# A change to a kernel

A Trainium2 kernel in Tile for eight cores. Each change is traced through the code before it is run; then its result is given, and at the end why.

## The inputs

From the reference program:

~~~python
D_MODEL = 1024
BATCH = 1
SEQ = 512
DEPTH = 1
GRID_W = 64
CTX_LEN = 256
F32 = jnp.float32
NORM_EPS = 1e-6
HG_HEADS = 4
HG_HEAD_DIM = 128
HG_WIDTH = HG_HEADS * HG_HEAD_DIM
HG_CHUNK = 32
HG_EXP_CLIP = 30.0
AT_HEADS = 8
AT_KV_HEADS = 2
AT_HEAD_DIM = 64
AT_GROUP = AT_HEADS // AT_KV_HEADS
AT_Q_BLOCK = 128
ROPE_THETA = 10000.0
HY_WIDTH = 512
HY_EMB_DIM = 33
HY_BANDS = (HY_EMB_DIM - 1) // 2
HY_FILTER_WIDTH = 64
HY_INNER = 2
HY_FAST_DECAY = 0.3
HY_SLOW_DECAY = 1.5
HY_TARGET = 1e-2
D_FF = 2816
SPLIT_SIZES = (HG_WIDTH, HG_WIDTH, HG_WIDTH, HG_WIDTH, HG_WIDTH,
               AT_HEADS * AT_HEAD_DIM, AT_KV_HEADS * AT_HEAD_DIM, AT_KV_HEADS * AT_HEAD_DIM,
               3 * HY_WIDTH, 3 * D_MODEL)
D_IN = sum(SPLIT_SIZES)
SPLIT_POINTS = tuple(sum(SPLIT_SIZES[:i + 1]) for i in range(len(SPLIT_SIZES) - 1))
kernel_name = "hybrid_dit_hgrn2_gqa_hyena_ctxprefix"
~~~

The reference program's inputs, by name, type and shape, before any split over the cores:

~~~text
x: bfloat16 [1, 512, 1024]
c: bfloat16 [1, 1024]
ctx: bfloat16 [1, 256, 1024]
c_ctx: bfloat16 [1024]
w_ada: bfloat16 [1, 1024, 6144]
b_ada: bfloat16 [1, 6144]
g_pre_mix: bfloat16 [1, 1024]
g_post_mix: bfloat16 [1, 1024]
g_pre_ffn: bfloat16 [1, 1024]
g_post_ffn: bfloat16 [1, 1024]
w_in: bfloat16 [1, 1024, 7936]
hg_lower_bounds: bfloat16 [1, 2, 512]
hg_norm: bfloat16 [1, 128]
q_norm: bfloat16 [1, 64]
k_norm: bfloat16 [1, 64]
hy_conv_w: bfloat16 [1, 3, 1536]
hy_conv_b: bfloat16 [1, 1536]
hy_w1: bfloat16 [1, 33, 64]
hy_b1: bfloat16 [1, 64]
hy_wi: bfloat16 [1, 2, 64, 64]
hy_bi: bfloat16 [1, 2, 64]
hy_freq: bfloat16 [1, 64]
hy_w_last: bfloat16 [1, 64, 1024]
hy_bias: bfloat16 [1, 512]
w_oa: bfloat16 [1, 512, 1024]
w_ob: bfloat16 [1, 512, 1024]
w_oc: bfloat16 [1, 512, 1024]
w_out: bfloat16 [1, 1024, 1024]
w_up: bfloat16 [1, 1024, 5632]
ffn_conv_w: bfloat16 [1, 3, 5632]
ffn_conv_b: bfloat16 [1, 5632]
w_down: bfloat16 [1, 2816, 1024]
~~~

## The kernel

This version passes the check below. Parts that the changes do not touch are left out, as marked.

~~~python
import math
import ml_dtypes
import numpy as np
import concourse.bass as bass
from concourse import mybir
F32 = mybir.dt.float32
BF = mybir.dt.bfloat16
U8 = mybir.dt.uint8
AF = mybir.ActivationFunctionType
OP = mybir.AluOpType
GROUPS = [list(range(8))]
EPS = 1e-6
L = 512
ds = bass.ds
def input_shard_spec():
    c8 = ("core_a", "core_b", "hbm")
    return {
        "w_oa": (None, None, c8),
        "w_ob": (None, None, c8),
        "w_oc": (None, None, c8),
        "w_down": (None, c8, None),
    }
def _tables():
# ... lines 24 to 41 left out
    dft = np.stack([np.cos(ang), np.sin(ang)], axis=1)
# ... lines 43 to 45 left out
    col = np.tile(np.arange(64), rows).astype(np.float32)
# ... lines 47 to 89 left out
def kernel(tc, ins, outs, dbg=None):
    nc = tc.nc
    T = {k: nc.inline_tensor(v, name="tab_" + k) for k, v in _tables().items()}
# ... lines 93 to 101 left out
    ):
        def S(name, shape, dt=BF):
            return sb.tile(list(shape), dt, name=name)
        def temps(tag, bufs):
            return lambda name, shape, dt=BF: wk.tile(list(shape), dt, name=name, tag=tag, bufs=bufs)
        VH, VT, VY = temps("th", 4), temps("ta", 5), temps("ty", 4)
        def banks(tag, bufs):
            return lambda shape, dt=F32: psp.tile(list(shape), dt, name=tag, tag=tag, bufs=bufs)
        PA, PS, PC = banks("pa", 2), banks("ps", 2), banks("pc", 2)
        PB = lambda shape, dt=F32: PS([128, 1024], F32)
        def gather(dst, src_, stream, whole=None):
            with tc.collective(
                replica_groups=GROUPS, shared_outs=[dst if whole is None else whole], sems=1, stream=stream
            ) as cc:
                n = cc.remote_dma_broadcast_einops(dst, src_, remote_sem=cc.sems[0], repeat="R p f -> S p R f")
                cc.wait_inc(cc.sems[0], n, acquire=[dst if whole is None else whole])
        def dump(name, ap):
            if dbg is not None:
                dbg(nc, name, ap)
        ident = S("ident", [128, 128])
        VA = S("VA", [16, 128])
        VB = S("VB", [10, 128])
        VB2 = S("VB2", [28, 128])
        vh = S("vh", [128, 28], F32)
        VC = S("VC", [4, 64])
        VC2 = S("VC2", [17, 64])
        VD = S("VD", [8, 384])
# ... lines 129 to 135 left out
        wxv = S("wxv", [128, 8, 128])
# ... lines 137 to 143 left out
        cf = S("cf", [128, 12 + 128], F32)
        wl = S("wl", [64, 2, 64])
        decay = S("decay", [128, 4, 64], F32)
        cb = S("cb", [128, 512 + 1024])
        dft = S("dft", [128, 4, 2, L])
# ... lines 149 to 161 left out
        def load(out_, in_, lag=2):
            d = sp.dma_start(out=out_, in_=in_)
            if len(big) >= lag:
                tc.add_manual_dep(
                    d.ins,
                    big[-lag].ins.name,
                    mybir.DependencyInfo(mybir.DependencyClass.Sync, mybir.DependencyReason.DATA),
                    reason="few loads in flight",
                )
            big.append(d)
# ... lines 172 to 187 left out
        def win(out_, col, n):
            load(out_, w_in[:, :, ds(col, n)])
# ... lines 190 to 222 left out
        win(wxv[:, :, 0:64], pid * 64 + 3840, 64)
        win(wxv[:, :, 64:128], pid * 64 + 4352, 64)
        for g in range(3):
            win(wg[:, :, g, :], pid * 128 + 4864 + 1024 * g, 128)
# ... lines 227 to 250 left out
        dve.memset(epst[:], EPS)
        PSc = S("PSc", [128, 4, 257], F32)
        pe_ = PSc[:].rearrange("p (a b) c -> p a b c", b=2)
        dve.memset(pe_[:, :, 0, 256:257], 1.0)
        dve.memset(pe_[:, :, 1, 0:1], 1.0)
        zero1 = S("zero1", [128, 1], F32)
        dve.memset(zero1[:], 0.0)
        perm = cb[:, 0:512].rearrange("p (a b) -> p a b", a=4)
        sel = cb[:, 512:1536].rearrange("p (j g b) -> p j g b", j=2, g=4)
        quarter = S("quarter", [128, 4, 128])
        pool.memset(quarter[:], 0.0)
        for g in range(4):
            pool.memset(quarter[:, g, 32 * g : 32 * g + 32], 1.0)
        gate = [None]
        inphase = []
        def order(inst, after):
            tc.add_manual_dep(
                inst.ins,
                after.ins.name,
                mybir.DependencyInfo(mybir.DependencyClass.NoSync, mybir.DependencyReason.DATA),
                reason="table",
            )
        def phase(setname):
            g = act.preload_act_table_set(setname)
            for i_ in inphase:
                order(g, i_)
            inphase.clear()
            inphase.append(g)
            gate[0] = g
        def ACT(*a, **k):
            r = act.activation(*a, **k)
            if gate[0] is not None:
                order(r, gate[0])
            inphase.append(r)
            return r
        def sigmoids(f, k, z):
            n_ = z.shape[-1]
            t_ = wk.tile([128, 2, 256], F32, name="tnh", tag="ty", bufs=4)
            tv_ = t_[:] if len(z.shape) == 3 else t_[:, 0, :]
            ACT(tv_, z, AF.Tanh, scale=0.5)
            dve.tensor_scalar(f, tv_, 0.5, 0.5, OP.mult, OP.add)
            act.activation(k, tv_, AF.Identity, bias=half[:], scale=-0.5)
        def rstd_from(out_ap, in_ap, n):
            ACT(out_ap, in_ap, AF.Ln, bias=epst[0 : out_ap.shape[0], :], scale=1.0 / n)
            ACT(out_ap, out_ap, AF.Exp, scale=-0.5)
        gate[0] = g0
        inphase.append(g0)
        with tc.high_priority():
# ... lines 299 to 313 left out
            for g in range(2):
# ... lines 315 to 320 left out
                else:
                    act.copy(xt[:, g], b[:])
            def xgather(g):
                gather(xa[:, g].rearrange("p r k t -> p r (k t)"), xt[:, g].rearrange("p k t -> p (k t)"), "x%d" % g, xa[:, g])
            xgather(0)
        with tc.high_priority():
            bk = PA([128, 16], BF)
            pe.transpose(bk[:], VA[:], ident[0:16, 0:16])
            src = S("src", [128, 8, 2])
            ACT(src[:].rearrange("p k s -> p s k"), bk[:].rearrange("p (s k) -> p s k", s=2), AF.Silu)
            bk = PA([128, 10], BF)
            pe.transpose(bk[:], VB[:, :], ident[0:10, 0:10])
            vb = S("vb", [128, 10], F32)
            dve.tensor_copy(vb[:], bk[:])
            b = PA([128, 4])
            for j in range(2):
                for k in range(8):
# ... lines 338 to 341 left out
            modi = dve.tensor_tensor(
                mod[:],
                b[:].rearrange("p (j s) -> p j s", s=2),
                vb[:, 8:10].unsqueeze(2).to_broadcast([128, 2, 2]),
                OP.add,
            )
            mall = S("mall", [128, 16, 2], F32)
            gather(mall[:].rearrange("p (r j) s -> p r (j s)", r=8), mod[:].rearrange("p j s -> p (j s)"), "ada", mall[:])
        modp = S("modp", [128, 4], F32)
        pi = pool.tensor_copy(modp[:], mod[:].rearrange("p j s -> p (j s)"))
        with tc.high_priority(), tc.issue_after(pi.ins):
            xgather(1)
        gs1 = S("gs1", [128, 8, 2], F32)
        with tc.high_priority():
            dve.scalar_tensor_tensor(
                gs1[:], mall[:, 8:16, :], 1.0, vb[:, 0:8].unsqueeze(2).to_broadcast([128, 8, 2]), OP.add, OP.mult
            )
            hx = S("hx", [128, 8, 768])
            for k in range(8):
                xk = xa[:, k // 4, :, k % 4, :]
                lastd = dve.tensor_scalar(
                    hx[:, k, 0:512].rearrange("p (r t) -> p r t", r=8),
                    xk[:, :, 0:64],
                    gs1[:, k, 0:1],
                    mall[:, k, 0:1],
                    OP.mult,
                    OP.add,
                )
                xc_ = hx[:, k, 512:768].rearrange("p (r t) -> p r t", r=8)
                if k % 2:
                    act.activation(xc_, xk[:, :, 64:96], AF.Identity, bias=mall[:, k, 1:2], scale=gs1[:, k, 1:2])
                else:
                    pool.tensor_scalar(xc_, xk[:, :, 64:96], gs1[:, k, 1:2], mall[:, k, 1:2], OP.mult, OP.add)
        dump("hx", hx[:])
        def proj(out_ap, lhs, rhs):
            for k in range(8):
                pe.matmul(out_ap, lhs(k), rhs(k), start=k == 0, stop=k == 7)
        own = lambda k: hx[:, k, ds(th * 256, 256)]
        oth = lambda k: hx[:, k, ds(256 - th * 256, 256)]
        ctxr = lambda k: hx[:, k, 512:768]
        allx = lambda k: hx[:, k, 0:512]
        bk = PC([128, 4], BF)
        order(pe.transpose(bk[0:64, 0:4], VC[:, :], ident[0:4, 0:4]), lastm)
        vc = S("vc", [64, 4], F32)
        order(dve.tensor_copy(vc[:], bk[0:64, 0:4]), modi)
        frs = S("frs", [64, 1], F32)
        dve.tensor_scalar(frs[:], vc[:, 3:4], 1.0 / (2 * math.pi), None, OP.mult)
        order(dve.tensor_copy(hw1[:], hw1b[:]), modi)
        order(dve.tensor_copy(hwi[:], hwib[:]), modi)
        MAGIC = 12582912.0
        hall = S("hall", [64, 8, 64])
        curs = [zT[:]]
        def fstep(j):
            cur = curs[0]
            b = PC([64, 64])
            pe.matmul(b[:], hw1[:] if j == 0 else hwi[:, j - 1, :], cur, start=True, stop=True)
            y = wk.tile([64, 64], F32, name="fy", tag="fy", bufs=2)
            yi = dve.tensor_scalar(y[:], b[:], vc[:, j : j + 1], frs[:], OP.add, OP.mult)
            kf = wk.tile([64, 64], F32, name="fk", tag="fk", bufs=1)
            dve.tensor_scalar(kf[:], y[:], MAGIC, MAGIC, OP.add, OP.subtract)
            dve.tensor_tensor(y[:], y[:], kf[:], OP.subtract)
            h_ = S("fh%d" % j, [64, 64], F32 if j < 2 else BF)
            ACT(h_[:], y[:], AF.Sin, scale=2 * math.pi * (1 - 1e-6))
            curs[0] = h_[:]
            if j == 2:
                gather(hall[:], curs[0], "filt")
        for j in range(3):
            fstep(j)
# ... lines 410 to 412 left out
        def alt(tile_ap, m, lo, hi, slot_stride=256):
            base = tile_ap[:, 0, lo:hi]
            return bass.AP(
                base.tensor, base.offset, [list(base.ap[0]), [2 * m, (hi - lo) // (2 * m)], [slot_stride + m, 2], [1, m]]
            )
        b = PA([128, 2, 256])
        for g in range(2):
            proj(b[:, g, :], lambda k: w5[:, k, 1 + g, :], own)
        sigmoids(Tf[:], Kt[:], b[:])
        b = PC([128, 2, 256])
        for g in range(2):
            proj(b[:, g, :], lambda k: w5[:, k, 1 + g, :], ctxr)
        fc = VH("fc", [128, 2, 256], F32)
        kc = VH("kc", [128, 2, 256], F32)
        sigmoids(fc[:], kc[:], b[:])
        bq = PA([128, 256])
        proj(bq[:], lambda k: w5[:, k, 0, :], own)
        q0 = S("q0", [128, 256])
        dve.tensor_copy(q0[:], bq[:])
        dve.tensor_tensor(Qt[:, 0, :], bq[:], Tf[:, 1, :], OP.mult)
        dve.tensor_tensor(Qt[:, 1, :], bq[:], Tf[:, 0, :], OP.mult)
        K0 = S("K0", [128, 256])
        dve.tensor_tensor(K0[:], Kt[:, 0, :], Kt[:, 1, :], OP.add)
        AT = S("AT", [128, 6, 256])
        atdiag = bass.AP(AT[:].tensor, AT[:].offset, [list(AT[:].ap[0]), [384, 2], [1, 128]])
        b = PA([128, 2, 128])
        for c in range(2):
            pe.matmul(b[:, c, :], K0[:, c * 128 : c * 128 + 128], q0[:, c * 128 : c * 128 + 128], start=True, stop=True)
        dve.tensor_copy(atdiag, b[:])
        Tms = [Tf]
        def level(l):
            Tm = Tms[0]
            m = 1 << l
            nb = 256 // m
            if l < 7:
                b = PA([128, 2, 128])
                for c in range(2):
                    for e in range(2):
                        pe.matmul(
                            b[:, c, :].rearrange("p (a e m) -> p a e m", e=2, m=m)[:, :, e, :],
                            Kt[:, 1 - e, c * 128 : c * 128 + 128],
                            Qt[:, e, c * 128 : c * 128 + 128].rearrange("p (a e m) -> p a e m", e=2, m=m)[:, :, e, :],
                            start=True,
                            stop=True,
                        )
            else:
                b = PA([128, 2, 128])
                pe.matmul(b[:, 0, :], Kt[:, 0, 0:128], Qt[:, 1, 128:256], start=True, stop=True)
                pe.matmul(b[:, 1, :], Kt[:, 1, 128:256], Qt[:, 0, 0:128], start=True, stop=True)
            kv = alt(Kt[:], m, 0, 256)
            qv = alt(Qt[:], m, 0, 256)
            t0 = Tm[:, 0, 0:1]
            pstep = list(t0.ap[0])
            kt_in = bass.AP(t0.tensor, t0.offset + 1, [pstep, [2, nb // 2], [nb - 1, 2], [0, m]])
            qt_in = bass.AP(t0.tensor, t0.offset + nb + 1, [pstep, [2, nb // 2], [-nb - 1, 2], [0, m]])
            dve.tensor_tensor(qv, qv, qt_in, OP.mult)
            if l < 7:
                pool.tensor_tensor(kv, kv, kt_in, OP.mult)
                dve.copy_predicated(
                    atdiag, mask[:, l, :].unsqueeze(1).to_broadcast([128, 2, 128]), b[:]
                )
                Tn = S("T%d" % (l + 1), [128, 2, nb // 2], F32)
                tv = Tm[:].rearrange("p s (a e) -> p s a e", e=2)
                dve.tensor_tensor(Tn[:], tv[:, :, :, 0], tv[:, :, :, 1], OP.mult)
                Tms[0] = Tn
            else:
                act.copy(AT[:, 0, 128:256], b[:, 0, :])
                act.copy(AT[:, 1, 0:128], b[:, 1, :])
        level(0)
        b = PC([128, 256])
        proj(b[:], lambda k: w5[:, k, ds(2 - th, 1), :].rearrange("p a c -> p (a c)"), oth)
        fo = VH("fo", [128, 256], F32)
        ko = VH("ko", [128, 256], F32)
# ... lines 486 to 504 left out
        t1 = PS([128, 2, 512])
# ... lines 506 to 515 left out
        v2 = S("v2", [128, 15], F32)
        wx0 = S("wx0", [128, 5], F32)
        act.copy(v2[:], bk[:, 0:15])
        act.copy(wx0[:], bt[:])
        hyd, qn, kn = (v2[:, i : i + 1] for i in (12, 13, 14))
        kn8 = S("kn8", [128, 1], F32)
        act.mul(kn8[:], kn, 0.125)
        proj(bkx, lambda k: wkx[:, k, :], allx)
        level(1)
        proj(bqa, lambda k: w5[:, k, 4, :], own)
        proj(bkc, lambda k: wkx[:, k, 0:64], ctxr)
        level(2)
        bz = PC([128, 256])
        proj(bz[:], lambda k: w5[:, k, 3, :], own)
        zs = S("zs", [128, 256], F32)
        ACT(zs[:], bz[:], AF.Silu)
# ... lines 532 to 535 left out
        act.mul(kz[:, 0:512], bkx[0:64, :], kn8[0:64, :])
        z0 = S("z0", [128, 514])
        h2_ = slice(64, 128)
        dve.memset(z0[h2_, 0:514:513], 0.0)
        dve.tensor_copy(z0[h2_, 1:513], bkx[h2_, :])
        sqq = VT("sqq", [128, 256])
        sqk = VT("sqk", [64, 768])
        act.activation(sqq[:], bqa, AF.Square)
        act.activation(sqk[:, 0:512], bkx[0:64, :], AF.Square)
        act.mul(kz[:, 512:768], bkc, kn8[0:64, :])
        act.activation(sqk[:, 512:768], bkc, AF.Square)
        qzr = VT("qzr", [128, 2, 256])
        for s in range(2):
            dve.tensor_tensor(qzr[:, s, :], qz[:], ropeq[:, s, :], OP.mult)
        kzr = VT("kzr", [64, 2, 512])
        for s in range(2):
            dve.tensor_tensor(kzr[:, s, :], kz[:, 0:512], ropek[:, s, :], OP.mult)
        level(3)
        vall = S("vall", [128, 6, 192])
        def vt(i2):
            b = PC([128, 2, 192])
            for i in range(2):
                t0 = (i2 * 2 + i) * 128
                for k in range(8):
                    pe.matmul(b[:, i, :], hx[:, k, t0 : t0 + 128], wv[:, k, :], start=k == 0, stop=k == 7)
            act.copy(vall[:, 2 * i2 : 2 * i2 + 2, :], b[:])
        vt(0)
        level(4)
        bsq = t2[:, 1, 0:256]
        pe.matmul(bsq, bones[:], sqq[:], start=True, stop=True)
        t3 = PS([128, 1024])
        pe.matmul(t3[:, 0:512], ones[0:64, :], sqk[:, 0:512], start=True, stop=True)
        pe.matmul(t3[:, 512:768], ones[0:64, :], sqk[:, 512:768], start=True, stop=True)
        rq = VT("rq", [128, 256], F32)
        rk = S("rk", [128, 768], F32)
        rstd_from(rq[:], bsq, 64)
        rstd_from(rk[:], t3[:, 0:768], 64)
        vt(1)
        level(5)
        t4 = PS([128, 2, 512])
        for s in range(2):
            pe.matmul(t4[:, 0, 0:256], perm[:, s, :], qzr[:, s, :], start=s == 0, stop=s == 1)
        qrT = S("qrT", [128, 256])
        dve.tensor_tensor(qrT[:], t4[:, 0, 0:256], rq[:], OP.mult)
        krT = S("krT", [128, 768])
        t5 = PS([128, 1024])
        for s in range(2):
            pe.matmul(t5[:, 0:512], perm[0:64, 2 + s, :], kzr[:, s, :], start=s == 0, stop=s == 1)
        pe.matmul(t5[:, 512:768], perm[0:64, 2, :], kz[:, 512:768], start=True, stop=True)
        dve.tensor_tensor(krT[:], t5[:, 0:768], rk[:], OP.mult)
        vt(2)
        vtok = vall[:, :, 0:128]
        zb = zero1[:].to_broadcast([128, 256])
        def scan_suffix(slot, f):
            dve.tensor_tensor_scan(PSc[:, slot, 0:256][:, ::-1], f[:, ::-1], zb, 1.0, OP.mult, OP.add)
        def scan_prefix(slot, f):
            dve.tensor_tensor_scan(PSc[:, slot, 1:257], f, zb, 1.0, OP.mult, OP.add)
        scan_suffix(0, fc[:, 0, :])
        scan_prefix(1, fc[:, 1, :])
        scan_suffix(2, fo[:])
        scan_prefix(3, fo[:])
        Kc = S("Kc", [128, 2, 256])
        Ko = S("Ko", [128, 2, 256])
        pool.tensor_tensor(Kc[:, 0, :], kc[:, 0, :], PSc[:, 0, 1:257], OP.mult)
        pool.tensor_tensor(Kc[:, 1, :], kc[:, 1, :], PSc[:, 1, 0:256], OP.mult)
        pool.tensor_tensor(Ko[:, 0, :], ko[:], PSc[:, 2, 1:257], OP.mult)
        pool.tensor_tensor(Ko[:, 1, :], ko[:], PSc[:, 3, 0:256], OP.mult)
        cq = S("cq", [128, 2], F32)
        dve.scalar_tensor_tensor(
            cq[:], tht[:, ::-1], PSc[:, 2, 0:1], tht[:], OP.mult, OP.add
        )
        level(6)
        b = PC([128, 4, 128])
        for i in range(4):
            pe.matmul(b[:, i, :], hall[:, 2 * i : 2 * i + 2, :].rearrange("a r t -> a (r t)"), wl[:].rearrange("a g c -> a (g c)"), start=True, stop=True)
        hf = VY("hf", [128, 4, 2, 64], F32)
        for g in range(2):
            dve.tensor_tensor(hf[:, :, g, :], b[:, :, g * 64 : g * 64 + 64], decay[:], OP.mult)
        hsd = S("hsd", [128, 4, 2, 64])
        dve.tensor_tensor(hsd[:, :, 0, :], hf[:, :, 0, :], hf[:, :, 1, :], OP.add)
        dve.tensor_tensor(hsd[:, :, 1, :], hf[:, :, 0, :], hf[:, :, 1, :], OP.subtract)
        kr_ = S("kfr", [128, 4, 64], F32)
        ki_ = S("kfi", [128, 2, 4, 64], F32)
        level(7)
        mneg = S("mneg", [128, 4], F32)
        psm = S("psm", [128, 4], F32)
        PT = S("PT", [128, 4, 6, 128])
        pbf = [VT("pbf", [128, 768]) for t in range(4)]
        bm = S("bm", [128, 256])
        stiles = {}
        def score(t):
            i, j = t // 2, t % 2
            hp = slice(64 * j, 64 * j + 64)
            st = PS([128, 1024])
            lhs = qrT[hp, i * 128 : i * 128 + 128]
            pe.matmul(st[:, 0:512], lhs, krT[hp, 0:512], start=True, stop=True)
            pe.matmul(st[:, 512:768], lhs, krT[hp, 512:768], start=True, stop=True)
            stiles[t] = st
        def soft(t):
            st = stiles[t]
            dve.reduce_max(mneg[:, t : t + 1], st[:, 0:768], axis=mybir.AxisListType.X, negate=True)
            ACT(pbf[t][:], st[:, 0:768], AF.Exp, bias=mneg[:, t : t + 1], accum_out=psm[:, t : t + 1])
            dve.reciprocal(psm[:, t : t + 1], psm[:, t : t + 1])
        def ptr(t):
            i, j = t // 2, t % 2
            b = PA([128, 6, 128], BF)
            for c in range(6):
                pe.transpose(b[:, c, :], pbf[t][:, c * 128 : c * 128 + 128], ident[:])
            if t % 2:
                act.copy(PT[:, t], b[:])
            else:
                dve.tensor_copy(PT[:, t], b[:])
        pvs = {}
        def pv(t):
            b = PA([128, 64])
            for c in range(6):
                pe.matmul(b[:], PT[:, t, c, :], vall[:, c, 128:192], start=c == 0, stop=c == 5)
            ob = wk.tile([128, 64], BF, name="ob", tag="ob", bufs=4)
            dve.tensor_scalar(ob[:], b[:], psm[:, t : t + 1], None, OP.mult)
            pvs[t] = ob
        gz = S("gz", [128, 3, 512])
        gt = gz
        def gate_z(g):
            b = PC([128, 512])
            proj(b[:], lambda k: wg[:, k, g, :], allx)
            act.copy(gz[:, g, :], b[:])
        dgx = S("dgx", [128, 3, 128])
        dg0 = S("dg0", [128, 3, 64])
        for t_ in range(3):
            dve.tensor_scalar(dgx[:, t_, :], ident[:], wx0[:, t_ : t_ + 1], None, OP.mult)
            dve.tensor_scalar(dg0[h2_, t_, :], ident[h2_, 64:128], v2[h2_, 3 * t_ : 3 * t_ + 1], None, OP.mult)
        zx = S("zx", [128, 514])
        dve.memset(zx[:, 0:514:513], 0.0)
        score(0)
        score(1)
        Qc = S("Qc", [128, 2, 256])
        for s in range(2):
            dve.tensor_scalar(Qc[:, s, :], Qt[:, s, :], cq[:, s : s + 1], None, OP.mult)
        b = PA([128, 2, 256])
        for c in range(2):
            pe.matmul(
                b[:, c, :],
                Ko[:, ds(1 - th, 1), c * 128 : c * 128 + 128].rearrange("p a c -> p (a c)"),
                Qt[:, ds(th, 1), :].rearrange("p a c -> p (a c)"),
                start=True,
                stop=True,
            )
        act.copy(AT[:, 2:4, :], b[:])
        b = PA([128, 2, 256])
        for c in range(2):
            pe.matmul(b[:, c, :], Kc[:, 0, c * 128 : c * 128 + 128], Qc[:, 1, :], start=True, stop=False)
            pe.matmul(b[:, c, :], Kc[:, 1, c * 128 : c * 128 + 128], Qc[:, 0, :], start=False, stop=True)
        dve.tensor_copy(AT[:, 4:6, :], b[:])
        dump("AT", AT[:])
        bxv = PC([128, 512])
        proj(bxv[:], lambda k: wxv[:, k, :], allx)
        act.copy(zx[:, 1:513], bxv[:])
        soft(0)
        def kd(ft):
            b = PC([128, 2, 128])
            for cs in range(2):
                for i in range(4):
                    pe.matmul(
                        b[:, cs, :],
                        dft[:, i, cs, ft * 128 : ft * 128 + 128],
                        hsd[:, i, :, :].rearrange("p g c -> p (g c)"),
                        start=i == 0,
                        stop=i == 3,
                    )
            t1 = wk.tile([128, 2, 64], F32, name="kt", tag="kt", bufs=2)
            act.activation(t1[:, 0, :], b[:, 1, 0:64], AF.Copy, scale=cf[:, 4 + ft : 5 + ft])
            act.activation(t1[:, 1, :], b[:, 1, 64:128], AF.Copy, scale=cf[:, 8 + ft : 9 + ft])
            dve.scalar_tensor_tensor(
                kr_[:, ft, :], b[:, 0, 0:64], cf[:, ft : ft + 1], t1[:, 0, :], OP.mult, OP.add
            )
            dve.scalar_tensor_tensor(
                ki_[:, 0, ft, :], b[:, 0, 64:128], cf[:, 4 + ft : 5 + ft], t1[:, 1, :], OP.mult, OP.add
            )
        bo = PA([128, 256])
        for n_, c in enumerate((0, 1, 2, 3, 4, 5)):
            if c < 2:
                lhs = vtok[:, ds(th * 2 + c, 1), :].rearrange("p a c -> p (a c)")
            elif c < 4:
                lhs = vtok[:, ds(2 - th * 2 + (c - 2), 1), :].rearrange("p a c -> p (a c)")
            else:
                lhs = vtok[:, c, :]
            pe.matmul(bo[:], lhs, AT[:, c, :], start=n_ == 0, stop=n_ == 5)
        sqo = VH("sqo", [128, 256])
        act.activation(sqo[:], bo[:], AF.Square)
        b = PA([128, 256])
        pe.matmul(b[:], ones[:], sqo[:], start=True, stop=True)
        rso = VH("rso", [128, 256], F32)
        rstd_from(rso[:], b[:], 128)
        og = VH("og", [128, 256], F32)
        dve.scalar_tensor_tensor(og[:], bo[:], wx0[:, 4:5], zs[:], OP.mult, OP.mult)
        am = S("am", [128, 256])
        dve.tensor_tensor(am[:], og[:], rso[:], OP.mult)
        dump("am", am[:])
        c_all = S("c_all", [128, 8, 256])
        a_all = ada1
        b_all = S("b_all", [128, 8, 256])
        gather(a_all[:], am[:], "a")
        kd(0)
        soft(1)
        b = PC([128, 512])
        for t_ in range(3):
            pe.matmul(b[:], dgx[:, t_, :], zx[:, t_ : t_ + 512], start=t_ == 0, stop=t_ == 2)
        cvx = VY("cvx", [64, 512], F32)
        act.activation(cvx[:], b[0:64, :], AF.Identity, bias=wx0[0:64, 3:4])
        u = S("u", [64, 512])
        dve.scalar_tensor_tensor(u[:], b[64:128, :], wx0[64:128, 3:4], cvx[:], OP.add, OP.mult)
        ptr(0)
        pv(0)
        score(2)
        kd(1)
        b = PC([128, 4, 64], BF)
        for i in range(4):
            pe.transpose(b[:, i, :], u[:, i * 128 : i * 128 + 128], ident[0:64, 0:64])
        uT = S("uT", [128, 4, 64])
        act.copy(uT[:], b[:])
        ptr(1)
        pv(1)
        score(3)
        soft(2)
        b = PC([64, 512])
        for t_ in range(3):
            pe.matmul(b[:], dg0[h2_, t_, :], z0[h2_, t_ : t_ + 512], start=t_ == 0, stop=t_ == 2)
        cv0 = S("cv0", [64, 512], F32)
        act.activation(cv0[:], b[:], AF.Identity, bias=v2[0:64, 9:10])
        kd(2)
        kd(3)
        dve.tensor_scalar(ki_[:, 1], ki_[:, 0], -1.0, None, OP.mult)
        bU = PC([128, 2, 4, 64])
        for ft in range(4):
            for cs in range(2):
                for i in range(4):
                    pe.matmul(
                        bU[:, cs, ft, :],
                        dft[:, i, cs, ft * 128 : ft * 128 + 128],
                        uT[:, i, :],
                        start=i == 0,
                        stop=i == 3,
                    )
        y1 = VY("y1", [128, 2, 4, 64], F32)
        y2 = VY("y2", [128, 2, 4, 64], F32)
        dve.tensor_tensor(y1[:], bU[:], kr_[:].unsqueeze(1).to_broadcast([128, 2, 4, 64]), OP.mult)
        dve.tensor_tensor(y2[:, 0], bU[:, 1], ki_[:, 0], OP.mult)
        dve.tensor_tensor(y2[:, 1], bU[:, 0], ki_[:, 1], OP.mult)
        Y = S("Y", [128, 2, 4, 64])
        dve.tensor_tensor(Y[:], y1[:], y2[:], OP.add)
        soft(3)
        ptr(2)
        pv(2)
        gate_z(0)
        ptr(3)
        pv(3)
        b = PA([128, 256], BF)
        for t in range(4):
            j, i = t % 2, t // 2
            pe.transpose(b[64 * j : 64 * j + 64, i * 128 : i * 128 + 128], pvs[t][:], ident[:])
        act.copy(bm[:], b[:])
        dump("bm", bm[:])
        gather(b_all[:], bm[:], "b")
        by = PC([64, 512])
        for cs in range(2):
            for ft in range(4):
                pe.matmul(by[:], Y[:, cs, ft, :], dft[:, ft, cs, :], start=cs == 0 and ft == 0, stop=cs == 1 and ft == 3)
        ct = VY("ct", [128, 256], F32)
        cm = S("cm", [128, 256])
        for h in range(2):
            hp, ht = slice(64 * h, 64 * h + 64), slice(256 * h, 256 * h + 256)
            dve.scalar_tensor_tensor(ct[hp, :], u[:, ht], hyd[0:64, :], by[:, ht], OP.mult, OP.add)
            dve.tensor_tensor(cm[hp, :], ct[hp, :], cv0[:, ht], OP.mult)
        dump("cm", cm[:])
        gather(c_all[:], cm[:], "c")
        gate_z(1)
        gate_z(2)
        bk = PC([128, 28], BF)
        pe.transpose(bk[:], VB2[:], ident[0:28, 0:28])
        dve.tensor_copy(vh[:], bk[:])
        b = PC([128, 4])
        for j in range(4):
            for k in range(8):
                pe.matmul(
                    b[:, j : j + 1], ada2[:, k, j * 128 : j * 128 + 128], src[:, k, 0:1], start=k == 0, stop=k == 7
                )
        mod2 = S("mod2", [128, 4], F32)
        dve.tensor_tensor(mod2[:], b[:], vh[:, 0:4], OP.add)
        mall2 = S("mall2", [128, 32], F32)
        gather(mall2[:].rearrange("p (r j) -> p r j", r=8), mod2[:], "ada2", mall2[:])
        b = PC([128, 24], BF)
        for i, n_ in enumerate((128, 128, 96)):
            pe.transpose(b[0:n_, i * 8 : i * 8 + 8], VD[:, i * 128 : i * 128 + n_], ident[0:8, 0:8])
        vd = S("vd", [128, 24], F32)
        dve.tensor_copy(vd[:, 0:16], b[:, 0:16])
        dve.tensor_copy(vd[0:96, 16:24], b[0:96, 16:24])
        vdr = vd[:].rearrange("p (i r a) -> p i r a", i=3, r=4)
        b = PC([128, 8, 64], BF)
        for k in range(8):
            pe.transpose(b[:, k, :], xc[:, k * 128 : k * 128 + 128], ident[0:64, 0:64])
        xT = S("xT", [128, 8, 64])
        act.copy(xT[:], b[:])
        gm8 = S("gm8", [128, 8], F32)
        gs8 = S("gs8", [128, 8], F32)
        g5 = S("g5", [128, 8], F32)
        dve.tensor_tensor(gm8[:], mall2[:, 0:8], vh[:, 4:12], OP.mult)
        dve.scalar_tensor_tensor(gs8[:], mall2[:, 16:24], 1.0, vh[:, 12:20], OP.add, OP.mult)
        dve.tensor_tensor(g5[:], mall2[:, 24:32], vh[:, 20:28], OP.mult)
        sh8 = mall2[:, 8:16]
        wvf = wv[:].rearrange("p k c -> p (k c)").rearrange("p (z k t) -> p z k t", z=3, k=8)
        GS, SH, x1 = wvf[:, 0], wvf[:, 1], wvf[:, 2]
        pool.tensor_copy(GS, gs8[:].unsqueeze(2).to_broadcast([128, 8, 64]))
        pool.tensor_copy(SH, sh8.unsqueeze(2).to_broadcast([128, 8, 64]))
        b = PC([128, 256])
        for j in range(2):
            for g in range(4):
                dg = wk.tile([128, 128], BF, name="dg", tag="dg", bufs=2)
                dve.tensor_scalar(dg[:], ident[:], g5[:, 2 * g + j : 2 * g + j + 1], None, OP.mult)
                pe.matmul(b[:, j * 128 : j * 128 + 128], quarter[:, g, :], dg[:], start=g == 0, stop=g == 3)
        G5 = S("G5", [128, 256], F32)
        act.copy(G5[:], b[:])
        phase("sigmoid_and_others")
        for g in range(3):
            ACT(gt[:, g, :], gz[:, g, :], AF.Sigmoid)
        phase("natural_log_exp_and_others")
        ba = PA([128, 512])
        for k in range(4):
            pe.matmul(ba[:], woa[:, k, :], a_all[:, 2 * k : 2 * k + 2, :].rearrange("p a t -> p (a t)"), start=k == 0, stop=k == 3)
        bb = PA([128, 512])
        for k in range(4):
            pe.matmul(bb[:], wob[:, k, :], b_all[:, 2 * k : 2 * k + 2, :].rearrange("p a t -> p (a t)"), start=k == 0, stop=k == 3)
        bct = PS([128, 2, 512])
        bc = [bct[:, h, 0:256] for h in range(2)]
        for k in range(8):
            for h in range(2):
                hp = slice(64 * h, 64 * h + 64)
                pe.matmul(bc[h], woc[hp, k, :], c_all[hp, k, :], start=k == 0, stop=k == 7)
        m1 = VY("m1", [128, 512])
        m2 = VY("m2", [128, 512])
        m3 = VY("m3", [128, 512])
        mT = S("mT", [128, 512])
        dve.tensor_tensor(m1[:], ba[:], gt[:, 0, :], OP.mult)
        dve.tensor_tensor(m2[:], bb[:], gt[:, 1, :], OP.mult)
        dve.tensor_tensor(m1[:], m1[:], m2[:], OP.add)
        for h in range(2):
            ht = slice(256 * h, 256 * h + 256)
            dve.tensor_tensor(m3[:, ht], bc[h], gt[:, 2, ht], OP.mult)
        dve.tensor_tensor(
            mT[:].rearrange("p (s h t) -> p h s t", s=8, h=2),
            m1[:].rearrange("p (h s t) -> p h s t", s=8, h=2),
            m3[:].rearrange("p (h s t) -> p h s t", s=8, h=2),
            OP.add,
        )
        dump("mT", mT[:])
        ma = S("ma", [128, 8, 64])
        with tc.collective(replica_groups=GROUPS, shared_outs=[ma[:]], sems=1, stream="m") as cc:
# ... lines 892 to 901 left out
        def over_ch(ap):
            return ap.unsqueeze(2).to_broadcast([128, 8, 64])
        def over_blk(ap):
            return ap.unsqueeze(1).to_broadcast([128, 8, 64])
        def tok_rstd(name, src_ap):
            sq = VH(name + "q", [128, 8, 64])
            act.activation(sq[:], src_ap, AF.Square)
            b = PC([128, 64])
            for blk in range(8):
                pe.matmul(b[:], ones[:], sq[:, blk, :], start=blk == 0, stop=blk == 7)
            r = S(name, [128, 64], F32)
            rb = S(name + "b", [128, 64])
            ACT(r[:], b[:], AF.Ln, bias=epst[:], scale=1.0 / 1024)
            ACT(rb[:], r[:], AF.Exp, scale=-0.5)
            return rb
# ... lines 917 to 957 left out
        NI = (128, 128, 96)
# ... lines 959 to 1062 left out
~~~

## The check

Each version is built for the chip and then run in the instruction-level simulator with its race detector on. The run must end, and the outputs must be finite and agree with the reference within bounds. A version can fail by a data race, a semaphore race, a deadlock, NaN or inf, wrong values, a read of memory that it has not written, or a refusal by the build. The simulator fills memory that was never written with NaN and refuses most reads of bytes that still belong to an earlier tile. Tile gives a tile its slot at its first write; tiles of one tag take their slots in the order in which the code first writes them, while other ready work may be reordered; a deadlock over slots is found when the kernel is built. The race detector takes semaphore waits and drains, with what follows from them, as order. Queue order serves between TensorE's matmuls and transposes, except in the row-tile case below; on another engine it does not order a compute instruction's write after an earlier compute instruction's read, whatever the distance. It also counts as data races, when nothing orders them, two engines on one PSUM bank and 32-partition quadrant, reads included; two matmuls from different row tiles of one tiling mode into one bank and quadrant; and two Pool instructions in which different Q7 cores both read or both write the same 16 partitions, the cores being counted from each operand's start partition. A wait on an engine's compute instruction covers its earlier compute instructions. Most reads of SBUF or PSUM bytes last written under another tensor's name are refused, padding included.

## Change 1, to the kernel above

~~~diff
--- before.py
+++ after.py
@@ -257,10 +257,6 @@
         dve.memset(zero1[:], 0.0)
         perm = cb[:, 0:512].rearrange("p (a b) -> p a b", a=4)
         sel = cb[:, 512:1536].rearrange("p (j g b) -> p j g b", j=2, g=4)
-        quarter = S("quarter", [128, 4, 128])
-        pool.memset(quarter[:], 0.0)
-        for g in range(4):
-            pool.memset(quarter[:, g, 32 * g : 32 * g + 32], 1.0)
         gate = [None]
         inphase = []
         def order(inst, after):
@@ -353,11 +349,13 @@
             xgather(1)
         gs1 = S("gs1", [128, 8, 2], F32)
         with tc.high_priority():
-            dve.scalar_tensor_tensor(
+            gsi = dve.scalar_tensor_tensor(
                 gs1[:], mall[:, 8:16, :], 1.0, vb[:, 0:8].unsqueeze(2).to_broadcast([128, 8, 2]), OP.add, OP.mult
             )
             hx = S("hx", [128, 8, 768])
             for k in range(8):
+                if k == 4:
+                    mid = lastd
                 xk = xa[:, k // 4, :, k % 4, :]
                 lastd = dve.tensor_scalar(
                     hx[:, k, 0:512].rearrange("p (r t) -> p r t", r=8),
@@ -397,6 +395,8 @@
             pe.matmul(b[:], hw1[:] if j == 0 else hwi[:, j - 1, :], cur, start=True, stop=True)
             y = wk.tile([64, 64], F32, name="fy", tag="fy", bufs=2)
             yi = dve.tensor_scalar(y[:], b[:], vc[:, j : j + 1], frs[:], OP.add, OP.mult)
+            if j > 0:
+                order(yi, (gsi, mid)[j - 1])
             kf = wk.tile([64, 64], F32, name="fk", tag="fk", bufs=1)
             dve.tensor_scalar(kf[:], y[:], MAGIC, MAGIC, OP.add, OP.subtract)
             dve.tensor_tensor(y[:], y[:], kf[:], OP.subtract)
@@ -440,6 +440,7 @@
             pe.matmul(b[:, c, :], K0[:, c * 128 : c * 128 + 128], q0[:, c * 128 : c * 128 + 128], start=True, stop=True)
         dve.tensor_copy(atdiag, b[:])
         Tms = [Tf]
+        lvq = [None]
         def level(l):
             Tm = Tms[0]
             m = 1 << l
@@ -465,7 +466,7 @@
             pstep = list(t0.ap[0])
             kt_in = bass.AP(t0.tensor, t0.offset + 1, [pstep, [2, nb // 2], [nb - 1, 2], [0, m]])
             qt_in = bass.AP(t0.tensor, t0.offset + nb + 1, [pstep, [2, nb // 2], [-nb - 1, 2], [0, m]])
-            dve.tensor_tensor(qv, qv, qt_in, OP.mult)
+            lvq[0] = dve.tensor_tensor(qv, qv, qt_in, OP.mult)
             if l < 7:
                 pool.tensor_tensor(kv, kv, kt_in, OP.mult)
                 dve.copy_predicated(
@@ -550,6 +551,17 @@
         kzr = VT("kzr", [64, 2, 512])
         for s in range(2):
             dve.tensor_tensor(kzr[:, s, :], kz[:, 0:512], ropek[:, s, :], OP.mult)
+        b = PC([128, 4, 128])
+        for i in range(4):
+            pe.matmul(b[:, i, :], hall[:, 2 * i : 2 * i + 2, :].rearrange("a r t -> a (r t)"), wl[:].rearrange("a g c -> a (g c)"), start=True, stop=True)
+        hf = VY("hf", [128, 4, 2, 64], F32)
+        for g in range(2):
+            dve.tensor_tensor(hf[:, :, g, :], b[:, :, g * 64 : g * 64 + 64], decay[:], OP.mult)
+        hsd = S("hsd", [128, 4, 2, 64])
+        dve.tensor_tensor(hsd[:, :, 0, :], hf[:, :, 0, :], hf[:, :, 1, :], OP.add)
+        dve.tensor_tensor(hsd[:, :, 1, :], hf[:, :, 0, :], hf[:, :, 1, :], OP.subtract)
+        kr_ = S("kfr", [128, 4, 64], F32)
+        ki_ = S("kfi", [128, 2, 4, 64], F32)
         level(3)
         vall = S("vall", [128, 6, 192])
         def vt(i2):
@@ -587,7 +599,7 @@
         vtok = vall[:, :, 0:128]
         zb = zero1[:].to_broadcast([128, 256])
         def scan_suffix(slot, f):
-            dve.tensor_tensor_scan(PSc[:, slot, 0:256][:, ::-1], f[:, ::-1], zb, 1.0, OP.mult, OP.add)
+            order(dve.tensor_tensor_scan(PSc[:, slot, 0:256][:, ::-1], f[:, ::-1], zb, 1.0, OP.mult, OP.add), lvq[0])
         def scan_prefix(slot, f):
             dve.tensor_tensor_scan(PSc[:, slot, 1:257], f, zb, 1.0, OP.mult, OP.add)
         scan_suffix(0, fc[:, 0, :])
@@ -604,18 +616,29 @@
         dve.scalar_tensor_tensor(
             cq[:], tht[:, ::-1], PSc[:, 2, 0:1], tht[:], OP.mult, OP.add
         )
+        def kd(ft):
+            b = PC([128, 2, 128])
+            for cs in range(2):
+                for i in range(4):
+                    pe.matmul(
+                        b[:, cs, :],
+                        dft[:, i, cs, ft * 128 : ft * 128 + 128],
+                        hsd[:, i, :, :].rearrange("p g c -> p (g c)"),
+                        start=i == 0,
+                        stop=i == 3,
+                    )
+            t1 = wk.tile([128, 2, 64], F32, name="kt", tag="kt", bufs=2)
+            act.activation(t1[:, 0, :], b[:, 1, 0:64], AF.Copy, scale=cf[:, 4 + ft : 5 + ft])
+            act.activation(t1[:, 1, :], b[:, 1, 64:128], AF.Copy, scale=cf[:, 8 + ft : 9 + ft])
+            dve.scalar_tensor_tensor(
+                kr_[:, ft, :], b[:, 0, 0:64], cf[:, ft : ft + 1], t1[:, 0, :], OP.mult, OP.add
+            )
+            dve.scalar_tensor_tensor(
+                ki_[:, 0, ft, :], b[:, 0, 64:128], cf[:, 4 + ft : 5 + ft], t1[:, 1, :], OP.mult, OP.add
+            )
+        kd(0)
         level(6)
-        b = PC([128, 4, 128])
-        for i in range(4):
-            pe.matmul(b[:, i, :], hall[:, 2 * i : 2 * i + 2, :].rearrange("a r t -> a (r t)"), wl[:].rearrange("a g c -> a (g c)"), start=True, stop=True)
-        hf = VY("hf", [128, 4, 2, 64], F32)
-        for g in range(2):
-            dve.tensor_tensor(hf[:, :, g, :], b[:, :, g * 64 : g * 64 + 64], decay[:], OP.mult)
-        hsd = S("hsd", [128, 4, 2, 64])
-        dve.tensor_tensor(hsd[:, :, 0, :], hf[:, :, 0, :], hf[:, :, 1, :], OP.add)
-        dve.tensor_tensor(hsd[:, :, 1, :], hf[:, :, 0, :], hf[:, :, 1, :], OP.subtract)
-        kr_ = S("kfr", [128, 4, 64], F32)
-        ki_ = S("kfi", [128, 2, 4, 64], F32)
+        kd(1)
         level(7)
         mneg = S("mneg", [128, 4], F32)
         psm = S("psm", [128, 4], F32)
@@ -668,6 +691,9 @@
         dve.memset(zx[:, 0:514:513], 0.0)
         score(0)
         score(1)
+        bxv = PC([128, 512])
+        proj(bxv[:], lambda k: wxv[:, k, :], allx)
+        act.copy(zx[:, 1:513], bxv[:])
         Qc = S("Qc", [128, 2, 256])
         for s in range(2):
             dve.tensor_scalar(Qc[:, s, :], Qt[:, s, :], cq[:, s : s + 1], None, OP.mult)
@@ -687,30 +713,16 @@
             pe.matmul(b[:, c, :], Kc[:, 1, c * 128 : c * 128 + 128], Qc[:, 0, :], start=False, stop=True)
         dve.tensor_copy(AT[:, 4:6, :], b[:])
         dump("AT", AT[:])
-        bxv = PC([128, 512])
-        proj(bxv[:], lambda k: wxv[:, k, :], allx)
-        act.copy(zx[:, 1:513], bxv[:])
         soft(0)
-        def kd(ft):
-            b = PC([128, 2, 128])
-            for cs in range(2):
-                for i in range(4):
-                    pe.matmul(
-                        b[:, cs, :],
-                        dft[:, i, cs, ft * 128 : ft * 128 + 128],
-                        hsd[:, i, :, :].rearrange("p g c -> p (g c)"),
-                        start=i == 0,
-                        stop=i == 3,
-                    )
-            t1 = wk.tile([128, 2, 64], F32, name="kt", tag="kt", bufs=2)
-            act.activation(t1[:, 0, :], b[:, 1, 0:64], AF.Copy, scale=cf[:, 4 + ft : 5 + ft])
-            act.activation(t1[:, 1, :], b[:, 1, 64:128], AF.Copy, scale=cf[:, 8 + ft : 9 + ft])
-            dve.scalar_tensor_tensor(
-                kr_[:, ft, :], b[:, 0, 0:64], cf[:, ft : ft + 1], t1[:, 0, :], OP.mult, OP.add
-            )
-            dve.scalar_tensor_tensor(
-                ki_[:, 0, ft, :], b[:, 0, 64:128], cf[:, 4 + ft : 5 + ft], t1[:, 1, :], OP.mult, OP.add
-            )
+        kd(2)
+        b = PC([128, 512])
+        for t_ in range(3):
+            pe.matmul(b[:], dgx[:, t_, :], zx[:, t_ : t_ + 512], start=t_ == 0, stop=t_ == 2)
+        cvx = VY("cvx", [64, 512], F32)
+        act.activation(cvx[:], b[0:64, :], AF.Identity, bias=wx0[0:64, 3:4])
+        u = S("u", [64, 512])
+        dve.scalar_tensor_tensor(u[:], b[64:128, :], wx0[64:128, 3:4], cvx[:], OP.add, OP.mult)
+        soft(1)
         bo = PA([128, 256])
         for n_, c in enumerate((0, 1, 2, 3, 4, 5)):
             if c < 2:
@@ -735,36 +747,20 @@
         a_all = ada1
         b_all = S("b_all", [128, 8, 256])
         gather(a_all[:], am[:], "a")
-        kd(0)
-        soft(1)
-        b = PC([128, 512])
-        for t_ in range(3):
-            pe.matmul(b[:], dgx[:, t_, :], zx[:, t_ : t_ + 512], start=t_ == 0, stop=t_ == 2)
-        cvx = VY("cvx", [64, 512], F32)
-        act.activation(cvx[:], b[0:64, :], AF.Identity, bias=wx0[0:64, 3:4])
-        u = S("u", [64, 512])
-        dve.scalar_tensor_tensor(u[:], b[64:128, :], wx0[64:128, 3:4], cvx[:], OP.add, OP.mult)
         ptr(0)
         pv(0)
         score(2)
-        kd(1)
         b = PC([128, 4, 64], BF)
         for i in range(4):
             pe.transpose(b[:, i, :], u[:, i * 128 : i * 128 + 128], ident[0:64, 0:64])
         uT = S("uT", [128, 4, 64])
         act.copy(uT[:], b[:])
+        kd(3)
+        dve.tensor_scalar(ki_[:, 1], ki_[:, 0], -1.0, None, OP.mult)
         ptr(1)
         pv(1)
         score(3)
         soft(2)
-        b = PC([64, 512])
-        for t_ in range(3):
-            pe.matmul(b[:], dg0[h2_, t_, :], z0[h2_, t_ : t_ + 512], start=t_ == 0, stop=t_ == 2)
-        cv0 = S("cv0", [64, 512], F32)
-        act.activation(cv0[:], b[:], AF.Identity, bias=v2[0:64, 9:10])
-        kd(2)
-        kd(3)
-        dve.tensor_scalar(ki_[:, 1], ki_[:, 0], -1.0, None, OP.mult)
         bU = PC([128, 2, 4, 64])
         for ft in range(4):
             for cs in range(2):
@@ -783,19 +779,14 @@
         dve.tensor_tensor(y2[:, 1], bU[:, 0], ki_[:, 1], OP.mult)
         Y = S("Y", [128, 2, 4, 64])
         dve.tensor_tensor(Y[:], y1[:], y2[:], OP.add)
+        b = PC([64, 512])
+        for t_ in range(3):
+            pe.matmul(b[:], dg0[h2_, t_, :], z0[h2_, t_ : t_ + 512], start=t_ == 0, stop=t_ == 2)
+        cv0 = S("cv0", [64, 512], F32)
+        act.activation(cv0[:], b[:], AF.Identity, bias=v2[0:64, 9:10])
         soft(3)
         ptr(2)
         pv(2)
-        gate_z(0)
-        ptr(3)
-        pv(3)
-        b = PA([128, 256], BF)
-        for t in range(4):
-            j, i = t % 2, t // 2
-            pe.transpose(b[64 * j : 64 * j + 64, i * 128 : i * 128 + 128], pvs[t][:], ident[:])
-        act.copy(bm[:], b[:])
-        dump("bm", bm[:])
-        gather(b_all[:], bm[:], "b")
         by = PC([64, 512])
         for cs in range(2):
             for ft in range(4):
@@ -808,8 +799,16 @@
             dve.tensor_tensor(cm[hp, :], ct[hp, :], cv0[:, ht], OP.mult)
         dump("cm", cm[:])
         gather(c_all[:], cm[:], "c")
-        gate_z(1)
-        gate_z(2)
+        ptr(3)
+        pv(3)
+        b = PA([128, 256], BF)
+        for t in range(4):
+            j, i = t % 2, t // 2
+            pe.transpose(b[64 * j : 64 * j + 64, i * 128 : i * 128 + 128], pvs[t][:], ident[:])
+        act.copy(bm[:], b[:])
+        dump("bm", bm[:])
+        gather(b_all[:], bm[:], "b")
+        gate_z(0)
         bk = PC([128, 28], BF)
         pe.transpose(bk[:], VB2[:], ident[0:28, 0:28])
         dve.tensor_copy(vh[:], bk[:])
@@ -848,12 +847,16 @@
         pool.tensor_copy(SH, sh8.unsqueeze(2).to_broadcast([128, 8, 64]))
         b = PC([128, 256])
         for j in range(2):
-            for g in range(4):
-                dg = wk.tile([128, 128], BF, name="dg", tag="dg", bufs=2)
-                dve.tensor_scalar(dg[:], ident[:], g5[:, 2 * g + j : 2 * g + j + 1], None, OP.mult)
-                pe.matmul(b[:, j * 128 : j * 128 + 128], quarter[:, g, :], dg[:], start=g == 0, stop=g == 3)
+            dg = wk.tile([128, 4, 32], BF, name="dg", tag="dg", bufs=2)
+            g5j = g5[:].rearrange("p (g j) -> p g j", j=2)[:, :, j]
+            dve.tensor_copy(dg[:], g5j.unsqueeze(2).to_broadcast([128, 4, 32]))
+            pe.matmul(
+                b[:, j * 128 : j * 128 + 128], dg[:].rearrange("p g t -> p (g t)"), ident[:], start=True, stop=True
+            )
         G5 = S("G5", [128, 256], F32)
         act.copy(G5[:], b[:])
+        gate_z(1)
+        gate_z(2)
         phase("sigmoid_and_others")
         for g in range(3):
             ACT(gt[:, g, :], gz[:, g, :], AF.Sigmoid)
~~~

### Trace

**Step 1. Inventory, in diff order.**
- `quarter` and its Pool memsets go.
- `gsi` and `mid` name two DVE instructions. `order(yi, (gsi, mid)[j - 1])` adds NoSync edges for j = 1, 2.
- `lvq[0]` holds the DVE `qv` multiply of the latest level; both `scan_suffix` calls are ordered after it.
- The `hf`/`hsd` block (one `pc` bank, one `ty` slot) moves before `level(3)`. `kr_` and `ki_` move too.
- `kd` is defined earlier; kd(0) and kd(1) surround `level(6)`, kd(2) follows soft(0), kd(3) follows `uT`. Tags `pc` and `kt`.
- `bxv`, the `u` convolution and soft(1) move earlier; `cv0` moves after `Y`.
- The "c" gather now precedes "b". gate_z(0) follows "b"; gate_z(1) and gate_z(2) follow `G5`.
- `dg` becomes [128, 4, 32], with one matmul per j against `ident`.

**Step 2. G5 arithmetic.** The old output at row m = 32g + t, column n was the sum over k of `quarter[k, g, m] * dg_g[k, n]`, where only k = n survives. That gives g5[n, 2g + j]. The new lhsT is `dg[k, (g t)] = g5[k, 2g + j]` and rhs is `ident[k, n]`, so the output is dg[n, m] = g5[n, 2g + j]. For j = 1, g = 3, rows 96 to 127 hold g5[n, 7] in both. The view `"p (g j) -> p g j"` with j = 2 places index 2g + j at (g, j). Rounding to BF is the same, since the old product was with 1.0.

**Step 3. G5 legality.** `dve.tensor_copy` reads fp32 SBUF with a zero step and writes BF SBUF, 128 elements per partition. The stationary operand is 128×128 BF and the moving one is 128×128 BF. The output is 128 fp32 columns, within one bank. Does the second `start=True` damage columns 0:128? The Trainium skill's PSUM page says such a matmul clears bits over the bank, not data, and group j = 0 is already complete. With bufs=2, both `dg` tiles have a slot. Every byte of `dg` is written before the matmul.

**Step 4. Is `quarter` still read?** The printed lines have only the replaced use. Lines 917 to 957 and 959 to 1062 are left out and cannot be judged.

**Step 5. Filter ordering edges.** At j = 1, yi goes after `gsi`; at j = 2, after `mid`, which is `lastd` of k = 3 because the assignment occurs at k == 4 before `lastd` is rewritten. Could this form a cycle? `gsi` needs `mall` (gather "ada") and `vb`; `mid` needs xa[:, 0] (gather "x0"), `gs1` and `mall`. None needs `hall` or a `pc` tile in the printed lines, and both are traced before fstep. Across cores, "filt" now waits for "ada" and "x0", neither of which waits for "filt". Both ends are on DVE and share no data, so NoSync replaces no needed wait. Acyclic.

**Step 6. Scan edges.** At the calls, level(5) is the latest level, so `lvq[0]` is its `qv` instruction on DVE, traced earlier. The scans read fc or fo and write `PSc`; the multiply touches Qt and Tm. No data pair is covered by this edge, and it points backwards.

**Step 7. Early hf block.** It reads `hall` (written by the "filt" gather, acquired by `cc.wait_inc`), `wl` and `decay`, whose tiles are declared above; their loads fall in partly left-out lines. The four matmuls write 4 × 128 fp32 = 2048 bytes, one bank, each a closed group. The name `b` is rebound here: does a later line expect the old one? `level` and `vt` bind their own `b`, and the next outer use is `b = PA([128, 2, 256])`. `PE` may stall for `hall`, but "filt" needs only earlier instructions. Closed.

**Step 8. kd placement.** kd(0) reads all of `hsd` and parts of `dft` and `cf`; `hsd` is complete after the two DVE writes. `dft` loads are traced before their readers, so a load cannot wait for these matmuls. kt tiles, two slots: kd(2) takes kd(0)'s slot, freed by its DVE reads. `kr_` and `ki_[:, 0]` are filled for ft 0 to 3 before `ki_[:, 1]` is made and before y1 and y2. Inside kd, ACT and DVE read one bank; these accesses remain in the one `b` tensor, for which same-bank pairs of two engines are serialised.

**Step 9. `pc` slots.** The new order is bz, hf b, vt 0, vt 1, vt 2, kd0, kd1, bxv, kd2, conv, uT b, kd3, bU, cv0 b, by, gate0, bk, ada2's b, the VD b, the xT b, the G5 b, gate1, gate2. If the tiles are released in that order, each needs the tile two before it released. conv needs kd1... this is the wrong partner: conv's predecessor by two is bxv, released by `act.copy(zx...)`, which conv needs anyway. bU then needs uT b released, by `act.copy(uT...)`. by then needs bU released by y1 and y2, and by needs Y already. gate0 then needs cv0 b released by its activation. No consumer needs a later `pc` tile.

**Step 10. Row tiles.** The cv0 matmuls use partitions 64 to 127. If the tiles are released in order, their bank was kd3's, whose matmuls are followed by ACT and DVE reads that the release waits for, and gate0, the next tenant, waits for the ACT read of cv0 b. Thus semaphores, not mere queue order, separate the row tiles. The conv and uT transposes each use one row position.

**Step 11. Other tags.** `ty`: tnh tiles, hf, cvx, y1, y2, ct keep their relative order; with four slots, ct takes hf's, dead after `hsd`. `ps`: score(2) needs soft(0), score(3) needs soft(1), both earlier. `ta`: pbf 0 to 3 are still first written in index order. `pa`: bo, sum, ptr 0, pv 0 and the rest are unchanged; if the tiles are released in order, ptr(0) waits for og's read of bo, which also reads zs and wx0. `th` is unchanged.

**Step 12. Moved reads.** zx is memset at its two edge columns before bxv fills 1:513, so conv reads 514 written columns. `u` precedes the transposes and `cm`; `cv0` precedes `cm`. pvs[3] precedes the bm transposes. gate_z(1) and gate_z(2) read hx and wg, which no printed line in the crossed stretch writes, and come before the sigmoids of `gz`. The reuse of `wv` as GS and SH still follows vt.

**Step 13. Gather order and Pool.** "c" and "b" have separate streams, semaphores and destinations; every core runs the same order. Neither source needs the other's result. The deletion of the Pool memsets removes only writes of `quarter`, so no other buffer loses its initial write.

**Step 14. Weighing.** No fault follows from the printed lines. SBUF shrinks by 1 KiB per partition. The riskiest new access is the rewritten G5 matmul, closed by `dg[:]` as lhsT against `ident[:]`, which reproduces g5[n, 2g + j]. Next is the early read of `hall`, closed by `cc.wait_inc(..., acquire=...)`. The forecast is a pass, with a residue for left-out lines and builder ordering.

Verdict before the run: it passes the check (chance of passing: 88 in 100).

### Result

The version passed the check.

## Why change 1 passed

A near version read memory that it had not written, or went out of bounds:

~~~text
concourse.bass_interp.WorkerFailure: Worker process crashed during simulation: 1 (exit code 1), 5 (exit code 1), 6 (exit code 1), 7 (exit code 1), 8 (exit code 1)
Worker 1 raised RuntimeError: Attempt to read data for sbuf tensor kfr_645 (id: 111) accessed memory that's partially uninitialized
(The other workers' errors are in this exception's `raised`, and on stderr.)
~~~

From that version to this one (the hunks that bear on the fault; 7 others are left out):

~~~diff
--- before.py
+++ after.py
@@ -754,15 +748,18 @@
         b_all = S("b_all", [128, 8, 256])
         gather(a_all[:], am[:], "a")
-        kd(1)
+        ptr(0)
+        pv(0)
+        score(2)
+        b = PC([128, 4, 64], BF)
+        for i in range(4):
+            pe.transpose(b[:, i, :], u[:, i * 128 : i * 128 + 128], ident[0:64, 0:64])
+        uT = S("uT", [128, 4, 64])
+        act.copy(uT[:], b[:])
+        kd(3)
+        dve.tensor_scalar(ki_[:, 1], ki_[:, 0], -1.0, None, OP.mult)
         ptr(1)
         pv(1)
         score(3)
         soft(2)
-        kd(2)
-        b = PC([64, 512])
-        for t_ in range(3):
-            pe.matmul(b[:], dg0[h2_, t_, :], z0[h2_, t_ : t_ + 512], start=t_ == 0, stop=t_ == 2)
-        cv0 = S("cv0", [64, 512], F32)
-        act.activation(cv0[:], b[:], AF.Identity, bias=v2[0:64, 9:10])
         bU = PC([128, 2, 4, 64])
         for ft in range(4):
@@ -783,18 +780,12 @@
         Y = S("Y", [128, 2, 4, 64])
         dve.tensor_tensor(Y[:], y1[:], y2[:], OP.add)
+        b = PC([64, 512])
+        for t_ in range(3):
+            pe.matmul(b[:], dg0[h2_, t_, :], z0[h2_, t_ : t_ + 512], start=t_ == 0, stop=t_ == 2)
+        cv0 = S("cv0", [64, 512], F32)
+        act.activation(cv0[:], b[:], AF.Identity, bias=v2[0:64, 9:10])
         soft(3)
-        kd(3)
-        dve.tensor_scalar(ki_[:, 1], ki_[:, 0], -1.0, None, OP.mult)
         ptr(2)
         pv(2)
-        ptr(3)
-        pv(3)
-        b = PA([128, 256], BF)
-        for t in range(4):
-            j, i = t % 2, t // 2
-            pe.transpose(b[64 * j : 64 * j + 64, i * 128 : i * 128 + 128], pvs[t][:], ident[:])
-        act.copy(bm[:], b[:])
-        dump("bm", bm[:])
-        gather(b_all[:], bm[:], "b")
         by = PC([64, 512])
         for cs in range(2):
~~~

The move could most easily have broken on the k-space filter. `y1` multiplies `bU[:]` by `kr_[:].unsqueeze(1)`, so it reads all four `ft` blocks of `kfr`, and `y2` reads all of `ki_[:, 0]` and `ki_[:, 1]`. Each `kd(ft)` writes only `kr_[:, ft, :]` and `ki_[:, 0, ft, :]`.

In this version kd(0) and kd(1) surround `level(6)` and kd(2) follows soft(0). kd(3), followed by `dve.tensor_scalar(ki_[:, 1], ki_[:, 0], -1.0, ...)`, stands after `act.copy(uT[:], b[:])` and before `bU`. All four writes are therefore traced before the reads, and the tracked dependence orders them.

The near version had kd(3) and the negation after soft(3), behind `Y`. Its `y1` read `kr_[:, 3, :]` with no earlier write. The message names `kfr_645` as "partially uninitialized", which fits three blocks of four written. It does not name the reading instruction; `y1` is the only printed reader. The rule comes from the check and its message: a VectorE multiply such as `y1` may not read unwritten memory. In straight code like this, a tracked dependence can only point to a write already traced.

The early `hf` block is sound as well: `hall` is acquired by the "filt" gather before its matmuls read it.

On a chip. No chip run of this version is shown, and a pass in the simulator leaves that open.

The trace in hindsight. Step 8 decided it: "filled for ft 0 to 3 before `ki_[:, 1]` is made and before y1 and y2". Recounted, that holds, with kd(3) as the last writer.

The `G5` algebra of steps 2 and 3, the `pc` partners of step 9, the `ty` reuse of step 11 and the 1024 bytes of `quarter` in step 14 all recount correctly.

Steps 4, 7, 8 and 12 leaned on left-out lines for other uses of `quarter`, the loads of `wl`, `decay` and `dft`, and other uses of `wg`. The pass settles these for the simulator only. The final step named `G5` and `hall` as the riskiest, although the filter blocks were the place a near version broke.

To carry over. When per-index producer calls are spread out and moved around a consumer that reads the whole tile, count that every index's write is traced before that read, including any derived copy such as a negated half.
